# A change to a kernel

A Trainium2 kernel in raw Bass. Each change is traced through the code before it is run; then its result is given, and at the end why.

## The inputs

From the reference program:

~~~python
D_MODEL = 1024
BATCH = 1
SEQ = 512
DEPTH = 1
GLA_HEADS = 4
GLA_DK = 128
GLA_DV = 128
GLA_RANK = 16
GLA_TAU = 16.0
GLA_CHUNK = 64
CONV_CH = D_MODEL // 2
CONV_K = 3
SWA_Q_HEADS = 8
SWA_KV_HEADS = 2
SWA_HEAD_DIM = 64
SWA_WINDOW = 128
D_FF = 2816
FFN_CONV_K = 3
N_BRANCH = 3
EPS = 1e-6
MIX_SIZES = (
    GLA_HEADS * GLA_DK,
    GLA_HEADS * GLA_DK,
    GLA_HEADS * GLA_DV,
    GLA_HEADS * GLA_DV,
    GLA_RANK,
    CONV_CH,
    CONV_CH,
    CONV_CH,
    SWA_Q_HEADS * SWA_HEAD_DIM,
    SWA_KV_HEADS * SWA_HEAD_DIM,
    SWA_KV_HEADS * SWA_HEAD_DIM,
    N_BRANCH * D_MODEL,
)
D_IN_TOTAL = sum(MIX_SIZES)
N_META = 16
D_MIX = 2 * D_MODEL
HG_WIDTH = D_MIX // 2
HG_DK = 128
HG_HEADS = HG_WIDTH // 128
HG_DV = HG_WIDTH // HG_HEADS
HG_KEY = HG_HEADS * HG_DK
HG_CHUNK = 16
M2_WIDTH = D_MIX - HG_WIDTH
M2_HEADDIM = 64
M2_HEADS = M2_WIDTH // M2_HEADDIM
M2_STATE = 128
M2_GROUPS = 2
M2_HPG = M2_HEADS // M2_GROUPS
M2_GN = M2_GROUPS * M2_STATE
M2_CONV = 4
def setup_inputs(seed=0):
    out = dict(first_inputs(seed))
    for name, value in second_inputs(seed + 1).items():
        if name != "x":
            out[name + "_2"] = value
    return out
def setup_inputs(seed=0):
    import zlib
    import numpy as np
    out = dict(_drawn_inputs(seed))
    spreads = {}
    factors = {'gla_b_alpha': 8.0,
     'gla_norm_g': 7.108,
     'swa_sinks': 8.0,
     'g_ffn': 3.373,
     'hg_lb_logits_2': 8.0,
     'hg_norm_w_2': 3.248,
     'm2_conv_b_2': 3.42,
     'm2_d_2': 2.761,
     'ffn_conv_b_2': 4.798}
    for name, (base, spread) in spreads.items():
        noise = np.random.default_rng([zlib.crc32(name.encode()), seed]).standard_normal(out[name].shape)
        drawn = base * np.exp(spread * noise) if base else spread * noise
        out[name] = jnp.asarray(drawn.astype(out[name].dtype))
    for name, factor in factors.items():
        out[name] = (out[name] * factor).astype(out[name].dtype)
    return out
~~~

## The kernel

This version passes the check below. Parts that the changes do not touch are left out, as marked.

~~~python
from contextlib import ExitStack
import numpy as np
import concourse.bass as bass
from concourse import mybir
ALU = mybir.AluOpType
ACT = mybir.ActivationFunctionType
AXX = mybir.AxisListType.X
F32 = mybir.dt.float32
F32R = mybir.dt.float32r
I32 = mybir.dt.int32
P = 128
D = 1024
KD = D // P
SEQ = 512
META = 16
T2 = META + SEQ
BLK = 128
NBLK = SEQ // BLK
BANK = 512
EPS = 1e-6
GLA_H, GLA_C, GLA_RANK, GLA_TAU = 4, 64, 16, 16.0
# ... lines 22 to 26 left out
M2_T, M2_H, M2_G, M2_P = 8, 16, 2, 64
M2_R = 64
# ... lines 29 to 34 left out
GA = KD * GLA_RANK
# ... lines 36 to 59 left out
CONV_NO = {x: n + 1 for n, x in enumerate(CONVS)}
def plan():
# ... lines 62 to 64 left out
    o, at = {}, 0
    for name, n in (("gq", 512), ("gk", 512), ("gv", 512), ("gr", 512), ("ga", 16), ("cx", 512), ("cb", 512),
                    ("cc", 512), ("sq", 512), ("sk", 128), ("sv", 128), ("gates", 3072)):
        o[name] = at
        at += n
# ... lines 70 to 115 left out
GROUP_OF = {(k, i): n for n, (k, i, _) in enumerate(GROUPS)}
# ... lines 117 to 120 left out
END_NO = {u: n + 1 for n, u in enumerate(ENDS)}
# ... lines 122 to 144 left out
    return (USED, T2) if kind in ("oh", "om", "up2", "hg", "mz") else (0, T2)
# ... lines 146 to 158 left out
def u_columns(which, c0, c1):
    return slice(c0 + U_SHIFT[which], c1 + U_SHIFT[which])
# ... lines 161 to 169 left out
def schedule():
    after = {g: [] for g in range(NG)}
# ... lines 172 to 201 left out
    last = GLA_H + HG_H - 1
# ... lines 203 to 205 left out
        after[g].sort(key=lambda s: s[0] == "prep")
# ... lines 207 to 211 left out
    for kind, which in (("wo", "g_ffn"), ("down", "norm1"), ("om", "norm2"), ("down2", "final")):
        at = [(1, k) if kind == "om" else k for k in range(KD)]
        for k in range(KD):
            where = at[min(k + 1, KD - 1)] if kind == "om" else at[k]
# ... lines 216 to 218 left out
        if which == "norm1":
            put(kind, at[-1], ("bounds", 0))
        if which == "norm2":
            put(kind, at[-1], ("add_squares", which))
        put(kind, at[-1], ("norm", which))
    put("up", (2, 0), ("raw_meta", 0))
    for where in [("mb", 0), ("mc", 0)] + SSM_ORDER:
# ... lines 226 to 244 left out
        at = after[GROUP_OF[where]]
        if where[0] == "om":
            at[0:0] = pieces
        else:
            early = [x for x in pieces if x[0] == "silu" and where != ("oh", 2)]
            at[0:0] = early
            at.extend(x for x in pieces if x not in early)
# ... lines 252 to 264 left out
LAST_PARTS = (slice(0, SEQ // 2), slice(SEQ // 2, SEQ))
# ... lines 266 to 288 left out
PART_NO = {g: n + 1 for n, g in enumerate(g for g in range(NG) if GROUPS[g][0] in BOTH)}
# ... lines 290 to 293 left out
def program(nc, weights, w_ga, xT, metaT, params, consts, cmask, w_alpha, outT):
    with ExitStack() as ctx:
        def sb(name, shape, dt=F32, scope=ctx):
            return scope.enter_context(nc.sbuf_tensor(name, shape, dt))
        def sem(name):
            return ctx.enter_context(nc.semaphore(name))
        ps = ctx.enter_context(nc.psum_tensor("ps", [P, 8, BANK], F32))
# ... lines 301 to 311 left out
        pick = sb("pick", [P, M2_H], F32R)
        ac_st = sb("ac_st", [P, T2], F32R)
# ... lines 314 to 319 left out
        minus_low = cst[0:M2_R, 400:401]
# ... lines 321 to 323 left out
        def pc(name, i=0, rows=P):
            return par[0:rows, PCOL[name] + i:PCOL[name] + i + 1]
        def carve(arena):
            at = [0]
            def take(*shape, at_=None):
                n = int(np.prod(shape))
                a = at[0] if at_ is None else at_
                at[0] = max(at[0], a + n)
# ... lines 332 to 337 left out
            return take, at
# ... lines 339 to 360 left out
        take, at = carve(arena1[:, :])
# ... lines 362 to 369 left out
        ga_sb, wal = take(SEQ), take(GLA_H * P)
# ... lines 371 to 380 left out
        take, at = carve(arena2[:, :])
# ... lines 382 to 384 left out
        vf2 = take(T2)
        KC = take(NBLK, (SUB + 1) * BLK)
        kcm = take(2, META)
        qd2, qz2 = take(T2), take(NBLK, BLK)
        h_attn, h_ktok, h_vtok, h_state = (take(NBLK, BLK) for _ in range(4))
        h_am, h_ktm, h_vtm = take(META), take(P), take(P)
# ... lines 391 to 399 left out
        hg_end = at[0]
# ... lines 401 to 405 left out
        m_cols = take(2, NBLK, M2_H, at_=10 * T2)
        m_colm = take(2, M2_H, at_=10 * T2 + 2 * NBLK * M2_H)
        m_a = take(1, at_=10 * T2 + 2 * NBLK * M2_H + 2 * M2_H)
        m_al = take(2, NBLK, at_=10 * T2 + 2 * NBLK * M2_H + 2 * M2_H + 8)
        m_dte = take(2, NBLK, at_=10 * T2 + 2 * NBLK * M2_H + 2 * M2_H + 24)
        m_dec = take(2, NBLK, at_=10 * T2 + 2 * NBLK * M2_H + 2 * M2_H + 32)
        m_dtm = take(2, at_=10 * T2 + 2 * NBLK * M2_H + 2 * M2_H + 40)
# ... lines 413 to 416 left out
        m_btm = take(2, P, at_=o2 + 8 * P)
        m_cb = take(2, NBLK, BLK, at_=o2 + 10 * P)
        m_cbm = take(2, META, at_=10 * T2 + 2 * NBLK * M2_H + 2 * M2_H + 48)
        o2 += 18 * P
        m_x = take(2, T2, at_=o2)
        o2 += 2 * T2
        m_er = take(2, T2, at_=o2)
        o2 += 2 * T2
        m_at = take(2, NBLK, BLK, at_=o2)
        m_atm = take(2, META, at_=o2 + 8 * BLK)
        o2 += 8 * BLK + 2 * META
        m_xt = take(2, NBLK, P, at_=o2)
        m_xtm = take(2, P, at_=o2 + 8 * P)
        o2 += 10 * P
        m_z = [take(T2, at_=i * T2) for i in (6, 9)]
        m_sq = take(2, T2, at_=o2)
        o2 += 2 * T2
        m_st = take(NBLK, P, at_=11 * T2)
        assert max(o2, hg_end) <= N3, (o2, hg_end, N3)
        par_in, cst_in, meta_in, alpha_in = sem("par_in"), sem("cst_in"), sem("meta_in"), sem("alpha_in")
        ga_in, ga_hi_ok, ga_lo_ok, ga_end, ga_ok = (sem("ga_" + x) for x in ("in", "hi", "lo", "end", "ok"))
        first_in, first_hi_ok, first_lo_ok = (sem("first_" + x) for x in ("in", "hi", "lo"))
        gain_in, x_in = sem("gain_in"), [sem(f"x_in{i}") for i in range(KD)]
        w_in = [sem(f"w_in{i}") for i in range(RAW)]
# ... lines 441 to 447 stand in the diff
        half_end, last_ok, last_sq, last_sum, last_rstd = (sem("last_" + x) for x in ("half", "tile", "square", "sum", "root"))
        final_g, final_r, out2_ok = sem("final_gained"), sem("final_root"), sem("out2_ok")
        u_hi_ok, u_lo_ok = sem("u_hi_ok"), sem("u_lo_ok")
        meta_hi_ok, meta_lo_ok = sem("meta_hi_ok"), sem("meta_lo_ok")
        gate2_ok = sem("gate2_ok")
        gain1_ok, gate_ok, up_ok = sem("gain1_ok"), sem("gate_ok"), sem("up_ok")
        out_ok, out_done = sem("out_ok"), sem("out_done")
        tile_lo = sem("tile_lo")
        act_part, silu_ok, f_ok = sem("act_part"), sem("silu_ok"), sem("f_ok")
        negb_ok, lbd_ok, lbe_ok, lb_ok = sem("negb_ok"), sem("lbd_ok"), sem("lbe_ok"), sem("lb_ok")
        pa_ok, sp_ok, cum_ok, exp_ok, ready = (sem(x) for x in ("pa_ok", "sp_ok", "cum_ok", "exp_ok", "ready"))
        sq_hi_ok, sq_lo_ok = sem("head_square_hi"), sem("head_square_lo")
        sc_turned, sc_ok = sem("scores_turned"), sem("scores_ok")
        st_a, st_b, st_c, st_d = sem("st_a"), sem("st_b"), sem("st_c"), sem("st_d")
        attn_ok, tok_ok, state_ok, o_ok, r_ok = (sem(x) for x in ("attn_ok", "tok_ok", "state_ok", "o_ok", "r_ok"))
        sw_s, sw_m, sw_e, sw_p, sw_t, sw_pt, sw_o = (sem(f"swa_{x}") for x in
                                                     ("scores", "max", "exp", "prob", "turned", "probT", "out"))
        sv_t, sv_ok, sw_hi, sw_lo = sem("sv_turned"), sem("sv_ok"), sem("swa_hi"), sem("swa_lo")
        ssm_sem = {x: sem("ssm_" + x) for x in
                   ("rest", "scaled", "dt", "cum", "turned", "stack", "tap", "conv", "cols", "bct", "bt", "cb", "x", "A", "row", "diff", "exp", "alast",
                    "decay", "dte", "xt", "attn", "ce", "B", "state", "C", "y", "gated", "sq", "added", "sum", "r", "v2hi")}
        block = ctx.enter_context(nc.Block())
        def acc(g, rows=P):
            c0, c1 = columns(g)
            return pf[0:rows, base_of(g):base_of(g) + c1 - c0]
# ... lines 473 to 487 left out
        def ga_cols(part):
            v = w_hi[:, SPL - 1, 0:2 * GA].rearrange("p (k two c) -> p k two c", two=2, c=GLA_RANK)
            return v[:, :, part, :]
        ga_raw = w_raw[:, RAW - 1, 0:GA].rearrange("p (k c) -> p k c", c=GLA_RANK)
# ... lines 492 to 506 left out
        def _(sp):
# ... lines 508 to 517 left out
            for s in range(1, SLABS):
# ... lines 519 to 526 left out
                if s == 2:
# ... lines 528 to 530 left out
                    for part in range(2):
                        rows = slice(GLA_RANK * part, GLA_RANK * (part + 1))
                        sp.dma_start(wal[rows, :], w_alpha).then_inc(alpha_in, 16)
                    sp.dma_start(h_res[:, :, 0:META], metaT.rearrange("(k p) t -> p k t", p=P)).then_inc(meta_in, 16)
            n = KD - POOL_TILES
            for part, c in enumerate(LAST_PARTS):
                for k0, k1 in ((3, 5), (5, 7), (7, 8)):
                    sp.wait_ge(out_ok, n * part + k1 - POOL_TILES)
                    sp.dma_start(out_v[:, k0:k1, c], h_res[:, k0:k1, META + c.start:META + c.stop]).then_inc(out_done, 16)
            sp.wait_ge(out_done, 16 * 10)
        @block.gpsimd
        def _(pool):
            def ssm_sq(t):
                if t % 4 == 0 or t == M2_T - 1:
                    return
                pool.wait_ge(ssm_sem["sq"], t + 1)
                if t % 4 > 1:
                    pool.wait_ge(ssm_sem["added"], 3 * (t // 4) + t % 4 - 1)
                total = m_sq[:, t // 4, USED:]
                nc.gpsimd.tensor_tensor(total, total, m_z[t % 2][:, USED:], ALU.add).then_inc(ssm_sem["added"], 1)
            def last_tiles():
                pool.wait_ge(final_g, POOL_TILES)
                for part, c in enumerate(LAST_PARTS):
                    pool.wait_ge(final_r, part + 1)
                    for k in range(POOL_TILES):
                        nc.gpsimd.tensor_tensor(ffn[:, k, c], ffn[:, k, c], r_bc[:, c], ALU.mult).then_inc(out2_ok, 1)
            def second_zeros():
# ... lines 558 to 564 stand in the diff
                if kind == "ssm_sq":
                    ssm_sq(i)
            last_tiles()
        @block.tensor
        def _(pe):
            def mm(out, lhsT, rhs, start=True, stop=True):
                return nc.tensor.matmul(out, lhsT, rhs, start=start, stop=stop)
            def turn(out, x):
                k = x.shape[0]
                return nc.tensor.transpose(out, x, ident[0:k, 0:k])
            def group(g):
                if g == 0:
                    return
                kind, idx, units = GROUPS[g]
                c0, c1 = columns(g)
                if TURN[g]:
                    evacuated(pe, [k for k in range(g) if slot_of(k) == slot_of(g)][-1])
                elif g >= FIRST2:
                    for k in LAST1[g]:
                        evacuated(pe, k)
                if g == FIRST2:
                    pe.wait_ge(meta_lo_ok, 1)
                if g == LAST_UP + 2:
# ... lines 588 to 590 left out
                for n, (_, _, _, op, i) in enumerate(units):
# ... lines 592 to 618 left out
                    if kind == "dt":
                        both = w_hi[:, s % SPL, w:w + 2 * M2_R]
                        if n:
                            for a, b in cuts:
                                mm(out[0:M2_R, a:b], both[:, 0:M2_R], lo[:, a:b], start=False, stop=False)
                        for a, b in cuts:
                            last = mm(out[:, a:b], both, hi[:, a:b], start=(n == 0), stop=(n == len(units) - 1))
                        if n == 0:
                            for a, b in cuts:
                                mm(out[0:M2_R, a:b], both[:, 0:M2_R], lo[:, a:b], start=False, stop=False)
# ... lines 629 to 632 left out
                    for j, (wt, x) in enumerate(((wh, hi), (wl, hi), (wh, lo))):
# ... lines 634 to 642 left out
            def first_groups(_):
# ... lines 644 to 646 left out
                r = GLA_RANK
                for k in range(KD):
                    at = u_columns("g_mix", META, T2)
                    hi, lo = u_hi[:, k, at], u_lo[:, k, at]
# ... lines 651 to 664 left out
                    for j, (wt, x) in enumerate(((wh, hi), (wl, hi), (wh, lo))):
                        last = mm(acc(0), wt, x, start=(k == 0 and j == 0), stop=(k == KD - 1 and j == 2))
                last.then_inc(unit_end, 1)
            def seven_squares():
                pe.wait_ge(sq_added, (KD - 1) * NORMS.index("final") + KD - 2)
                for part, c in enumerate(LAST_PARTS):
# ... lines 671 to 675 left out
            def last_group(_):
# ... lines 677 to 679 left out
                for part, c in enumerate(LAST_PARTS):
                    for n, (_, _, _, _, i) in enumerate(units):
# ... lines 682 to 691 left out
                        wh, wl = w_hi[:, s % SPL, w:w + P], w_lo[:, s % SPL, w:w + P]
                        for j, (wt, x) in enumerate(((wh, hi), (wl, hi), (wh, lo))):
                            last = mm(last_acc(part), wt, x, start=(n == 0 and j == 0), stop=(n == len(units) - 1 and j == 2))
                        if part and u in END_NO:
                            last.then_inc(unit_end, 1)
                    if part == 0:
                        last.then_inc(half_end, 1)
            def norm(which):
                first, n = sums(which)
                pe.wait_ge(zeroed, 1)
                pe.wait_ge(sq_added, (KD - 1) * (NORMS.index(which) + 1))
                if which == "norm1":
                    pe.wait_ge(meta_sum, 1)
                    mm(ps[:, 5, 0:META], ones[:, :], ffn[:, 4, 0:META])
                    mm(ps[:, 6, :], ones[:, :], r_bc[:, 0:SEQ])
                    pe.wait_ge(scaled_sum, 1)
                    mm(ps[:, 7, :], ones[:, :], ffn[:, 0, :]).then_inc(sum_ok, 1)
                    return
                for a, b in halves(n):
                    last = mm(pf[:, first + a:first + b], ones[:, :], r_bc[:, a:b])
                last.then_inc(sum_ok, 1)
            def pre(n):
# ... lines 714 to 722 stand in the diff
                evacuated(pe, GROUP_OF[("gv", n) if gla else ("hi", n - GLA_H)])
                if n:
                    pe.wait_ge(state_ok, n)
                    pe.wait_ge(o_ok, n)
# ... lines 727 to 749 stand in the diff
            def head_b(n):
                gla = n < GLA_H
                kt, vt = (g_ktok, g_vtok) if gla else (h_ktok, h_vtok)
# ... lines 753 to 759 stand in the diff
                if not gla:
                    for b in range(NBLK):
                        last = turn(ps[:, 5, b * BLK:(b + 1) * BLK], h_attn[:, b, :])
                    last.then_inc(sc_turned, 1)
            def head_c(n):
                gla = n < GLA_H
                vt, at_, st, qz = (g_vtok, g_attn, g_state, g_qZ) if gla else (h_vtok, h_attnT, h_state, qz2)
                pe.wait_ge(state_ok, n + 1)
                if not gla:
                    pe.wait_ge(sc_ok, n - GLA_H + 1)
                for b in range(NBLK):
                    out = ps[:, 5, b * BLK:(b + 1) * BLK]
                    inter = not gla or b > 0
                    last = mm(out, vt[:, b, :], at_[:, b, :], stop=not inter)
# ... lines 774 to 780 stand in the diff
                pe.wait_ge(sq_lo_ok, n + 1)
                _, hi, lo = square_parts(n)
                m = 0 if gla else META - USED
                every = ones_r[:, :].broadcast_to((P, P))
                mm(ps[:, 6, :], every, hi[:, m:], stop=False)
                last = mm(ps[:, 6, :], every, lo[:, m:], start=False)
                if not gla:
                    mm(ps[:, 7, 416:418], every, hi[:, 0:m], stop=False)
                    last = mm(ps[:, 7, 416:418], every, lo[:, 0:m], start=False)
                last.then_inc(st_d, 1)
            def swa_v():
                evacuated(pe, GROUP_OF[("sv", 0)])
                for b in range(NBLK):
                    last = turn(ps[:, 4, b * P:(b + 1) * P], s_vf[:, b * P:(b + 1) * P])
                last.then_inc(sv_t, 1)
            def swa_a(n):
                b, th = n // SWA_G, n % SWA_G
                if n == 0:
                    evacuated(pe, GROUP_OF[("sk", 0)])
                    evacuated(pe, GROUP_OF[("sq", SWA_T - 1)])
                    pe.wait_ge(sv_ok, 1)
                else:
                    pe.wait_ge(sw_m, n)
                c0 = SWA_W if b == 0 else 0
                for i in range(2):
                    for g in range(SWA_G):
                        lo = slice(SWA_HD * g, SWA_HD * (g + 1))
# ... lines 808 to 811 left out
            def swa_b(n):
# ... lines 813 to 816 left out
                for t in range(SWA_T):
                    for j in range(1 if b == 0 else 0, 2):
                        col = 6 * BANK + 256 * t + BLK * j
                        last = turn(pf[:, col:col + BLK], s_P[:, t, j * BLK:(j + 1) * BLK])
                last.then_inc(sw_t, 1)
            def swa_c(n):
# ... lines 823 to 826 left out
                for i in range(2):
                    js = range(1 if b == 0 else 0, 2)
                    at = (2 * th + i) * BLK
                    for j in js:
                        for g in range(SWA_G):
                            lo = slice(SWA_HD * g, SWA_HD * (g + 1))
                            last = mm(ps[lo, 3, at:at + BLK], s_vtok[:, b - 1 + j, lo], s_PT[:, 2 * g + i, j, :],
# ... lines 834 to 836 left out
            def ssm_dt():
                pe.wait_ge(S["cum"], 1)
                pe.wait_ge(state_ok, GLA_H + HG_H)
                for i, v in enumerate((ac_t, dt_t)):
                    for b in range(NBLK):
                        turn(ps[:, 4, 64 * i + 16 * b:64 * i + 16 * b + 16],
                             v[0:M2_H, META + b * BLK:META + (b + 1) * BLK])
                    last = turn(ps[0:META, 4, 128 + 16 * i:144 + 16 * i], v[0:M2_H, 0:META])
                last.then_inc(S["turned"], 1)
            def ssm_bc(g):
                pe.wait_ge(S["x"], CONV_NO[("mc", g)])
                pe.wait_ge(S["cols"], 1)
                pe.wait_ge(r_ok, GLA_H + HG_H)
                if g:
                    pe.wait_ge(S["y"], 3)
                    pe.wait_ge(S["state"], 3)
                for b in range(NBLK):
                    cols = slice(META + b * BLK, META + (b + 1) * BLK)
                    turn(ps[:, 4, b * P:(b + 1) * P], m_bc[g][:, cols])
                    mm(ps[:, 5, b * P:(b + 1) * P], m_bc[g][:, cols], m_bc[2 + g][:, cols])
                turn(ps[0:META, 7, 0:128], m_bc[g][:, 0:META])
                mm(ps[0:META, 7, 128:144], m_bc[g][:, 0:META], m_bc[2 + g][:, 0:META]).then_inc(S["bct"], 1)
            def ssm_a(t):
                pe.wait_ge(S["x"], CONV_NO[("mx", t)])
                if t == 0:
                    pe.wait_ge(S["stack"], 1)
                if t in (0, 3):
                    pe.wait_ge(S["bt"], 1 + t // 3)
                    pe.wait_ge(S["cb"], 1 + t // 3)
                if t:
                    pe.wait_ge(S["y"], t)
# ... lines 868 to 887 stand in the diff
            def ssm_c(t):
                pe.wait_ge(S["state"], t + 1)
                pe.wait_ge(S["attn"], t + 1)
                side = [slice(M2_P * i, M2_P * (i + 1)) for i in range(2)]
                for b in range(NBLK):
                    out = [ps[rows, 4, b * P:(b + 1) * P] for rows in side]
                    for i, rows in enumerate(side):
                        mm(out[i], m_xt[:, 0, b, rows], m_at[:, i, b, :], stop=False)
# ... lines 896 to 902 stand in the diff
                pe.wait_ge(S["attn"], 5 if g == 0 else M2_T)
                pe.wait_ge(S["state"], 5 if g == 0 else M2_T)
                parts = [m_sq[:, g, :]]
                if g:
                    pe.wait_ge(S["sq"], M2_T)
                    parts.append(m_z[(M2_T - 1) % 2])
                for out, c0, c1 in ((ps[:, 5, :], META, T2), (ps[:, 6, 384:386], USED, META)):
                    for j, x in enumerate(parts):
                        last = mm(out, ones[:, :], x[:, c0:c1], start=(j == 0), stop=(j == len(parts) - 1))
                last.then_inc(S["sum"], 1)
            def last_norm(which):
                if which == "final":
                    last_square(1)
            stages = {"norm": last_norm, "ga": first_groups, "group": group, "pre": pre, "head_a": head_a, "head_b": head_b,
                      "head_c": head_c, "head_d": head_d, "swa_v": lambda _: swa_v(), "swa_a": swa_a,
                      "swa_b": swa_b, "swa_c": swa_c, "ssm_dt": lambda _: ssm_dt(), "ssm_bc": ssm_bc,
                      "ssm_a": ssm_a, "ssm_b": ssm_b, "ssm_c": ssm_c, "ssm_sum": ssm_sum}
            for kind, i in STEPS:
                if (kind, i) == ("group", NG - 1):
                    last_group(i)
                elif kind in stages:
                    stages[kind](i)
        @block.scalar
        def _(act):
# ... lines 927 to 953 left out
            def group(g):
# ... lines 955 to 991 left out
                elif kind == "dt":
                    exp_ln()
                    f(m_a[0:M2_R, :], pc("a_log", rows=M2_R), ACT.Exp)
                    product_done(act, g)
                    f(lf2[0:M2_R, :], acc(g)[M2_R:P, :], ACT.Copy).then_inc(ssm_sem["rest"], 1)
                elif kind == "mb" and i == 0:
                    b = pc("dt_bias", rows=M2_R)
                    act.wait_ge(ssm_sem["scaled"], 1)
                    f(dt_t[0:M2_R, :], sp[0:M2_R, :], ACT.Relu, bias=b)
                    link(f(sp[0:M2_R, :], sp[0:M2_R, :], ACT.Abs, bias=b))
                    link(f(sp[0:M2_R, :], sp[0:M2_R, :], ACT.Exp, scale=-1.0))
                    f(sp[0:M2_R, :], sp[0:M2_R, :], ACT.Ln, bias=ones[0:M2_R, 0:1]).then_inc(ssm_sem["dt"], 1)
# ... lines 1004 to 1033 left out
            def first_slab(part):
                c = slice(part * PER * UNIT // 2, (part + 1) * PER * UNIT // 2)
# ... lines 1036 to 1106 left out
            def last_norm():
                act.wait_ge(sq_added, (KD - 1) * NORMS.index("final") + KD - 3)
                for part, c in enumerate(LAST_PARTS):
# ... lines 1110 to 1116 left out
                for part, c in enumerate(LAST_PARTS):
# ... lines 1118 to 1135 left out
            def pre(n):
                exp_ln()
                act.wait_ge(pa_ok, n + 1)
# ... lines 1139 to 1156 left out
            def head_a(n):
                act.wait_ge(st_a, n + 1)
                gla = n < GLA_H
                f(g_ktok if gla else h_ktok, ps[:, 5, :].rearrange("p (b t) -> p b t", t=BLK), ACT.Copy)
                last = f(g_vtok if gla else h_vtok, ps[:, 6, :].rearrange("p (b t) -> p b t", t=BLK), ACT.Copy)
                if not gla:
                    act.wait_ge(attn_ok, n + 1)
                    f(h_ktm[0:META, :], ps[0:META, 7, 16:144], ACT.Copy)
                    last = f(h_vtm[0:META, :], ps[0:META, 7, 144:272], ACT.Copy)
# ... lines 1166 to 1170 left out
            def head_c(n):
                gla = n < GLA_H
# ... lines 1173 to 1176 left out
                if gla:
# ... lines 1178 to 1224 left out
            def ssm_bc(g):
# ... lines 1226 to 1230 left out
                f(m_btm[0:META, g, :], ps[0:META, 7, 0:128], ACT.Copy).then_inc(S["bt"], 1)
            def ssm_a(t):
                act.wait_ge(S["A"], t + 1)
                for i in range(2):
# ... lines 1235 to 1238 left out
                    last = f(m_atm[0:META, i, :], ps[0:META, 7, 16 * i:16 * i + 16], ACT.Relu, scale=-1.0,
# ... lines 1240 to 1252 left out
                f(m_atm[0:META], m_atm[0:META], ACT.Exp, scale=-1.0)
# ... lines 1254 to 1283 left out
        def _(dve):
# ... lines 1285 to 1309 left out
            def low_until(until):
                for s in range(low[0], until):
                    n = min(PER, len(UNITS) - PER * s) * UNIT
                    dve.wait_ge(w_hi_ok, s + 1)
                    if s == STEP_SLAB:
                        raw, hi = (t[:, s % k, :].rearrange("p (k c) -> p k c", c=UNIT) for t, k in ((w_raw, RAW), (w_hi, SPL)))
                        tt(hi[:, :, M2_R:], raw[:, :, 0:M2_R], hi[:, :, 0:M2_R], ALU.subtract).then_inc(w_lo_ok, 1)
# ... lines 1317 to 1325 left out
            def first_slab(part):
                c = slice(part * PER * UNIT // 2, (part + 1) * PER * UNIT // 2)
# ... lines 1328 to 1358 left out
            def group(g):
# ... lines 1360 to 1377 left out
                if g == 0:
                    mul(ga_sb[0:2 * GLA_RANK, :], ps[0:2 * GLA_RANK, 6, :], r[0:2 * GLA_RANK, :]).then_inc(ga_ok, 1)
# ... lines 1380 to 1385 left out
                elif kind in ("gv", "hi"):
                    if i:
                        dve.wait_ge(st_a, i if kind == "gv" else GLA_H + i)
                    mul(vf1 if kind == "gv" else vf2, x, r).then_inc(free, 1)
# ... lines 1390 to 1448 left out
                elif kind == "dt":
                    rows = slice(0, M2_R)
                    dve.wait_ge(S["rest"], 1)
                    tt(sp[rows, :], x[rows, :], lf2[rows, :], ALU.add).then_inc(free, 1)
                    dve.wait_ge(free, TURN[g] + 1)
                    mul(sp[rows, :], sp[rows, :], r[rows, :]).then_inc(S["scaled"], 1)
# ... lines 1455 to 1462 left out
            def step_sizes():
                rows = slice(0, M2_R)
                dve.wait_ge(S["dt"], 1)
                V.tensor_scalar(m_a[rows, :], m_a[rows, :], -1.0, None, ALU.mult)
                link(tt(dt_t[rows, :], dt_t[rows, :], sp[rows, :], ALU.add))
                link(V.tensor_scalar(sp[rows, :], dt_t[rows, :], m_a[rows, 0:1], None, ALU.mult))
                V.tensor_tensor_scan(ac_t[rows, :], seg128[rows, :], sp[rows, :], 0.0, ALU.mult, ALU.add)\
# ... lines 1470 to 1493 left out
            def raw(which_k):
# ... lines 1495 to 1500 left out
                at = u_columns(which, c0, c1)
                V.scalar_tensor_tensor(out=u_lo[:, k, at], in0=h_res[:, k, c0:c1], scalar=gain_of(which, k),
                                       in1=u_hi[:, k, at], op0=ALU.mult, op1=ALU.subtract).then_inc(u_lo_ok, 1)
# ... lines 1504 to 1537 left out
            def norm(which):
                if which == "final":
                    for part, c in enumerate(LAST_PARTS):
                        at = slice(META + c.start, META + c.stop)
# ... lines 1542 to 1545 left out
                        tt(h_res[:, KD - 1, at], last_acc(part), h_res[:, KD - 1, at], ALU.add).then_inc(last_ok, 1)
                        dve.wait_ge(last_rstd, part + 1)
                        for k in range(POOL_TILES, KD):
                            scaled(h_res[:, k, at], h_res[:, k, at], pc(which, k), ps[:, 6, c]).then_inc(out_ok, 1)
                if which == "g_mix":
                    dve.wait_ge(par_in, 16)
                    V.memset(g_attn, 0.0)
                    taps = slice(PCOL["m2conv"], PCOL["m2convb"] + 12)
# ... lines 1554 to 1574 left out
            def bc(v, n):
                return v.unsqueeze(len(v.shape)).broadcast_to(tuple(v.shape) + (n,))
            def pre(n):
# ... lines 1578 to 1582 left out
                cum = gcum.rearrange("p (c t) -> p c t", t=GLA_C)
                e = [ge[:, j, :].rearrange("p (c t) -> p c t", t=GLA_C) for j in range(3)]
                tt(e[1], cum, bc(cum[:, :, GLA_C // 2 - 1], GLA_C), ALU.subtract)
                tt(e[2], cum, bc(cum[:, :, GLA_C - 1], GLA_C), ALU.subtract).then_inc(cum_ok, 1)
            def prep(n):
                if n < GLA_H:
# ... lines 1589 to 1595 left out
                    q4, k4 = qf1.rearrange(v, c=2, t=GLA_C), kf1.rearrange(v, c=2, t=GLA_C)
                    eL, eB = ge[:, 2, :].rearrange(v, c=2, t=GLA_C), gcum.rearrange(v, c=2, t=GLA_C)
                    d = eB[:, :, :, GLA_C - 1]
                    mul(g_kL, k4[:, :, 0, :], eL[:, :, 0, :])
                    mul(g_kZ[:, :, GLA_C:], k4[:, :, 1, :], eL[:, :, 1, :])
                    mul(g_qZ[:, :, 0:GLA_C], q4[:, :, 0, :], eB[:, :, 0, :])
                    mul(g_D, d[:, :, 0], d[:, :, 1])
                    link(mul(g_qB, q4[:, :, 1, :], eB[:, :, 1, :]))
                    mul(g_kZ[:, :, 0:GLA_C], g_kL, bc(d[:, :, 1], GLA_C))
                    mul(g_qZ[:, :, GLA_C:], g_qB, bc(d[:, :, 0], GLA_C))
# ... lines 1606 to 1621 left out
                if i == 0:
                    dve.wait_ge(cleared, 1)
                half_mul(qd2, q2[n % 2], e2[:, 0, :])
                link(mul(kcm[:, 0, :], k2[:, 0:META], e2[:, 1, 0:META]))
                mul(kcm[:, 1, :], kcm[:, 0, :], e2[:, 0, META - 1:META].broadcast_to((P, META)))
# ... lines 1627 to 1632 left out
                mul(qz2.rearrange("p b t -> p (b t)").rearrange("p (c t) -> p c t", t=HG_C),
                    qd2[:, META:T2].rearrange("p (c t) -> p c t", t=HG_C), bc(h_lead, HG_C))
# ... lines 1635 to 1655 left out
            def scores_kept(n):
                gla = n < GLA_H
                dve.wait_ge(st_a, n + 1)
                m4 = (msk[:, 0:P] if gla else below).unsqueeze(1).broadcast_to((P, NBLK, BLK))
                last = V.copy_predicated(g_attn if gla else h_attn, m4,
                                         ps[:, 4, :].rearrange("p (b t) -> p b t", t=BLK))
                if not gla:
                    last = V.copy_predicated(h_am[0:META, :], msk[0:META, 0:META], ps[0:META, 7, 0:16])
                last.then_inc(attn_ok, 1)
            def head_b(n):
                gla = n < GLA_H
                dve.wait_ge(st_b, n + 1)
                st, dd = (g_state, g_D) if gla else (h_state, h_D)
                if gla:
# ... lines 1670 to 1672 left out
                first = 1 if gla else 0
# ... lines 1674 to 1685 left out
            def head_v(n):
                gla = n < GLA_H
                dve.wait_ge(r_ok, n + 1)
                i = n if gla else n - GLA_H
                o, r, gate = (g_o, g_osq, g_gate[:, i % 2, :]) if gla else (
                    h_o[:, USED:], h_or[:, USED:], h_gate[:, i % 2, USED:])
                hi, lo = (y_hi[:, i, :], y_lo[:, i, :]) if gla else (v_hi[:, i, :], v_lo[:, i, :])
                link(V.scalar_tensor_tensor(out=o, in0=o, scalar=pc("gla_norm" if gla else "hg_norm", i), in1=r,
# ... lines 1694 to 1706 left out
                    return v.rearrange("p (g t) -> p g t", g=SWA_G)
                sink = pairs(par[:, PCOL["sinks"]:PCOL["sinks"] + SWA_G * SWA_T])[:, :, 2 * th:2 * th + 2]
                link(tt(pairs(s_small[:, 0, :]), pairs(s_small[:, 0, :]), sink, ALU.max))
                V.tensor_scalar(s_small[:, 1, :], s_small[:, 0, :], -1.0, None, ALU.mult)
                tt(pairs(s_small[:, 2, :]), sink, pairs(s_small[:, 0, :]), ALU.subtract).then_inc(sw_m, 1)
                dve.wait_ge(sw_e, n + 1)
                link(tt(s_small[:, 5, :], s_small[:, 3, :], s_small[:, 4, :], ALU.add))
                link(V.reciprocal(s_small[:, 5, :], s_small[:, 5, :]))
                mul(s_P[:, :, c0:], s_P[:, :, c0:], bc(s_small[:, 5, :], 256 - c0)).then_inc(sw_p, 1)
            def swa_c(n):
                b, th = n // SWA_G, n % SWA_G
                to = slice(8 + 2 * th, 10 + 2 * th)
                dve.wait_ge(sw_o, n + 1)
                x = ps[:, 3, 2 * th * BLK:2 * (th + 1) * BLK].rearrange("p (t c) -> p t c", c=BLK)
                hi = y_hi[:, to, b * BLK:(b + 1) * BLK]
                link(V.tensor_copy(hi, x))
                tt(y_lo[:, to, b * BLK:(b + 1) * BLK], x, hi, ALU.subtract).then_inc(sw_lo, 1)
            def ssm_dt(_):
                V.tensor_copy(pick[:, :], cst[:, 384:400])
                link(V.tensor_copy(ac_hi[0:M2_R, :], ac_t[0:M2_R, :]))
                dve.wait_ge(S["turned"], 1)
                V.scalar_tensor_tensor(out=ac_st[0:M2_R, :], in0=ac_hi[0:M2_R, :], scalar=minus_low, in1=ac_t[0:M2_R, :],
                                       op0=ALU.mult, op1=ALU.add).then_inc(S["stack"], 1)
# ... lines 1730 to 1735 stand in the diff
                V.copy_predicated(m_cb[:, g], m4, ps[:, 5, :].rearrange("p (b t) -> p b t", t=BLK))
                V.copy_predicated(m_cbm[0:META, g, :], msk[0:META, 0:META], ps[0:META, 7, 128:144])\
                    .then_inc(S["cb"], 1)
            def ssm_a(t):
                g, h0 = t // 4, 2 * t
                rm = slice(0, META)
                dve.wait_ge(S["A"], t + 1)
                dve.wait_ge(S["cols"], 1)
                dve.wait_ge(S["row"], t + 1)
                for i in range(2):
                    tt(m_dtm[rm, i:i + 1], ps[rm, 7, 16 * i + 15:16 * i + 16], m_colm[rm, 0, h0 + i:h0 + i + 1],
                       ALU.subtract)
                tt(m_dte, m_al, m_cols[:, 0, :, h0:h0 + 2].rearrange("p b i -> p i b"), ALU.subtract)\
                    .then_inc(S["diff"], 1)
                for i in range(2):
                    mul(m_er[:, i, META:T2], m_er[:, i, META:T2], m_bc[2 + g][:, META:T2])
                xt = ps[:, 6, :].rearrange("p (b i d) -> p b i d", b=NBLK, i=2)
                xtm = ps[rm, 7, 32:160].rearrange("p (i d) -> p i d", i=2)
                split = "p b (i d) -> p b i d"
                mul(m_xt[:, 0].rearrange(split, i=2), xt, bc(m_cols[:, 1, :, h0:h0 + 2], M2_P))
                mul(m_xtm[rm, 0, :].rearrange("p (i d) -> p i d", i=2), xtm, bc(m_colm[rm, 1, h0:h0 + 2], M2_P))
                dve.wait_ge(S["exp"], t + 1)
                mul(m_dte, m_dte, m_cols[:, 1, :, h0:h0 + 2].rearrange("p b i -> p i b"))
                link(mul(m_dtm[rm, :], m_dtm[rm, :], m_colm[rm, 1, h0:h0 + 2]))
                mul(m_xt[:, 1].rearrange(split, i=2), xt, bc(m_dte.rearrange("p i b -> p b i"), M2_P))
                mul(m_xtm[rm, 1, :].rearrange("p (i d) -> p i d", i=2), xtm, bc(m_dtm[rm, :], M2_P))\
                    .then_inc(S["xt"], 1)
            def ssm_am(t):
                g, rm = t // 4, slice(0, META)
                dve.wait_ge(S["decay"], t + 1)
                for i in range(2):
                    mul(m_at[:, i], m_at[:, i], m_cb[:, g])
                    last = mul(m_atm[rm, i, :], m_atm[rm, i, :], m_cbm[rm, g, :])
                last.then_inc(S["attn"], 1)
            def ssm_b(t):
                dve.wait_ge(S["B"], t + 1)
                link(V.tensor_copy(m_st[:, 0, :], ps[:, 7, 160:288]))
                for b in range(NBLK - 1):
                    for i in range(2):
                        c = slice(M2_P * i, M2_P * (i + 1))
# ... lines 1776 to 1783 left out
                madd(m_y[:, t, 0:META], m_x[:, t % 2, 0:META], pc("m2d", t), ps[:, 7, 288:304]).then_inc(S["y"], 1)
            def ssm_gate(t):
                dve.wait_ge(act_part, PART_NO[GROUP_OF[("mz", t)]])
                gate = m_z[t % 2][:, USED:]
                link(twice_silu(gate, full[:, t % 2, USED:], gate))
                dve.wait_ge(S["y"], t + 1)
                half_mul(m_y[:, t, USED:], m_y[:, t, USED:], gate).then_inc(S["gated"], 1)
            def ssm_v2(t):
                dve.wait_ge(S["v2hi"], t + 1)
                V.scalar_tensor_tensor(out=v_lo[:, t, :], in0=m_y[:, t, USED:], scalar=pc("m2norm", t), in1=v_hi[:, t, :],
                                       op0=ALU.mult, op1=ALU.subtract).then_inc(tile_lo, 1)
            stages = {"ga_parts": ga_parts, "first_slab": first_slab, "raw": raw, "raw_meta": raw_meta, "slab": lambda s: low_until(s + 1), "square": square, "add_squares": add_squares, "norm": norm, "bounds": bounds, "second_start": second_start, "group": group, "pre": pre, "prep": prep, "prep_sum": prep_sum, "head_a": head_a, "head_b": head_b,
                      "square_low": square_low, "head_d": head_d, "head_v": head_v, "hf_fin": hf_fin, "low": low_weights, "ssm_out": lambda m: om_add((0, m)), "ssm_am": ssm_am, "swa_a": swa_a, "swa_c": swa_c, "ssm_dt": ssm_dt,
                      "ssm_bc": ssm_bc, "ssm_a": ssm_a, "ssm_b": ssm_b, "ssm_c": lambda t: None if t == 6 else ssm_c(t), "ssm_gate": ssm_gate,
                      "ssm_v2": ssm_v2, "ssm_zero": ssm_zero, "taps": conv1, "silu": conv2}
            for kind, i in STEPS:
                if kind in stages:
                    V.drain()
                    stages[kind](i)
def constants():
    c = np.zeros((P, CW + SEQ), np.float32)
    c[:, 0:128] = np.eye(P)
    i, j = np.arange(P)[:, None], np.arange(2 * SWA_W)[None, :]
# ... lines 1807 to 1813 stand in the diff
    c[:, 404 + T2:CW] = (t >= 1) & ((t < META) | ((t - META) % BLK != 0))
    c[:, CW:] = (np.arange(SEQ) % GLA_C != 0)
    mask = (np.arange(P)[:, None] <= np.arange(P)[None, :]).astype(np.int32)
    return c, np.ascontiguousarray(np.concatenate([mask, mask.T], 1))
def lay_out(a):
    def rows_of(name, k):
        if name == "w_swa_o":
            return np.r_[k * SWA_HD:(k + 1) * SWA_HD, (k + SWA_T) * SWA_HD:(k + SWA_T + 1) * SWA_HD]
        return slice(k * P, (k + 1) * P)
    def cols_of(col):
        if isinstance(col, tuple):
            return np.r_[col[0]:col[0] + SWA_HD, col[1]:col[1] + SWA_HD]
        return slice(col, col + P)
    w = np.zeros((SLABS, P, PER * UNIT), np.float32)
    for u, (name, k, col, _, _) in enumerate(UNITS):
        m = a[name][0][rows_of(name, k), cols_of(col)]
        if name == "w_in_2" and col == 6656:
            m = np.concatenate([m] * 4, 1)
        w[u // PER, :, UNIT * (u % PER):UNIT * (u % PER) + m.shape[1]] = m
    p = np.zeros((P, NPAR), np.float32)
    def put(name, v):
        p[:, PCOL[name]:PCOL[name] + v.shape[1]] = v
    def tiles(v):
# ... lines 1837 to 1839 left out
    for name, v in (("g_mix", a["g_mix"][0]), ("g_ffn", a["g_ffn"][0]), ("b_alpha", a["gla_b_alpha"][0]),
# ... lines 1841 to 1844 left out
                    ("m2d", np.repeat(a["m2_d_2"][0], M2_P))):
# ... lines 1846 to 1851 left out
    put("sinks", np.broadcast_to(a["swa_sinks"][0][None, :], (P, 8)))
    for r in range(0, M2_R, M2_H):
        p[r:r + M2_H, PCOL["dt_bias"]] = a["m2_dt_bias_2"][0]
        p[r:r + M2_H, PCOL["a_log"]] = a["m2_a_log_2"][0]
# ... lines 1856 to 1858 left out
    ga = a["w_in"][0][:, 2048:2048 + GLA_RANK].reshape(KD, P, GLA_RANK).transpose(1, 0, 2).reshape(P, KD * GLA_RANK)
    return {"weights": w, "w_ga": np.ascontiguousarray(ga), "xT": np.ascontiguousarray(a["x"][0].T), "metaT": np.ascontiguousarray(a["meta_tokens_2"].T),
            "params": p, "consts": c, "cmask": mask, "w_alpha": np.ascontiguousarray(a["gla_w_alpha"][0])}
def kernel(**inputs):
    import concourse.bacc as bacc
    from concourse.bass_utils import run_bass_kernel_spmd
    arrays = lay_out({k: np.asarray(v) for k, v in inputs.items()})
# ... lines 1866 to 1871 left out
    return np.ascontiguousarray(r.results[0]["outT"].T)[None]
~~~

## The check

Each version is built for the chip and then run in the instruction-level simulator with its race detector on. The run must end, and the outputs must be finite and agree with the reference within bounds. A version can fail by a data race, a semaphore race, a deadlock, NaN or inf, wrong values, a read of memory that it has not written, or a refusal by the build. The simulator fills memory that was never written with NaN and refuses most reads of bytes that still belong to an earlier tile. The race detector takes semaphore waits and drains, with what follows from them, as order. Queue order serves between TensorE's matmuls and transposes, except in the row-tile case below; on another engine it does not order a compute instruction's write after an earlier compute instruction's read, whatever the distance. It also counts as data races, when nothing orders them, two engines on one PSUM bank and 32-partition quadrant, reads included; two matmuls from different row tiles of one tiling mode into one bank and quadrant; and two Pool instructions in which different Q7 cores both read or both write the same 16 partitions, the cores being counted from each operand's start partition. A wait on an engine's compute instruction covers its earlier compute instructions. Most reads of SBUF or PSUM bytes last written under another tensor's name are refused, padding included.

## Change 1, to the kernel above

~~~diff
--- before.py
+++ after.py
@@ -441,7 +441,7 @@
         w_hi_ok, w_lo_ok, unit_end = sem("w_hi_ok"), sem("w_lo_ok"), sem("unit_end")
         acc_free = [sem(f"acc_free{i}") for i in range(SLOTS1 + SLOTS2 + SLOTS3)]
         dve_chain, act_chain, zeroed = sem("dve_chain"), sem("act_chain"), sem("zeroed")
-        cleared = sem("second_cleared")
+        cleared, padded = sem("second_cleared"), sem("gla_padded")
         sq_ok, sq_added, sum_ok, rstd_ok = sem("sq_ok"), sem("sq_added"), sem("sum_ok"), sem("rstd_ok")
         sq2_ok, sq2_added, meta_sq, meta_sum = sem("sq2_ok"), sem("sq2_added"), sem("meta_sq"), sem("meta_sum")
         first_rstd, scaled_sum = sem("first_rstd"), sem("scaled_sum")
@@ -558,7 +558,14 @@
                 product_done(pool, GROUP_OF[("down", KD - 1)])
                 nc.gpsimd.memset(KC, 0.0)
                 nc.gpsimd.memset(h_attn, 0.0)
+                nc.gpsimd.memset(h_ktm, 0.0)
+                nc.gpsimd.memset(h_vtm, 0.0)
+                nc.gpsimd.memset(ac_st[M2_R:P, :].bitcast(F32), 0.0)
                 nc.gpsimd.memset(h_am, 0.0).then_inc(cleared, 1)
+            for rows in (slice(2 * GLA_RANK, 4 * GLA_RANK), slice(4 * GLA_RANK, P)):
+                nc.gpsimd.memset(wal[rows, :], 0.0)
+                last = nc.gpsimd.memset(ga_sb[rows, :], 0.0)
+            last.then_inc(padded, 1)
             for kind, i in STEPS:
                 if (kind, i) == ("second_start", 4):
                     second_zeros()
@@ -714,9 +721,10 @@
                 if n == 0:
                     pe.wait_ge(ga_ok, 1)
                     pe.wait_ge(alpha_in, 32)
+                    pe.wait_ge(padded, 1)
                 else:
                     pe.wait_ge(sp_ok, n)
-                mm(ps[:, 7, :], wal[0:2 * GLA_RANK, n * P:(n + 1) * P], ga_sb[0:2 * GLA_RANK, :]).then_inc(pa_ok, 1)
+                mm(ps[:, 7, :], wal[:, n * P:(n + 1) * P], ga_sb).then_inc(pa_ok, 1)
             def head_a(n):
                 pe.wait_ge(ready, n + 1)
                 gla = n < GLA_H
@@ -727,23 +735,28 @@
                     pe.wait_ge(r_ok, n)
                 if n == 0:
                     pe.wait_ge(cst_in, 48)
-                for b in range(NBLK):
-                    at = b * BLK
-                    if gla:
-                        c = GLA_C
+                starts = [b * BLK for b in range(NBLK)]
+                if gla:
+                    c = GLA_C
+                    for at in starts:
                         mm(ps[:, 4, at:at + c], kf1[:, at:at + BLK], qf1[:, at:at + c])
+                    for b, at in enumerate(starts):
                         mm(ps[0:c, 4, at + c:at + BLK], g_kL[:, b, :], g_qB[:, b, :])
                         mm(ps[c:BLK, 4, at + c:at + BLK], kf1[:, at + c:at + BLK], qf1[:, at + c:at + BLK])
+                    for b, at in enumerate(starts):
                         turn(ps[:, 5, at:at + BLK], g_kZ[:, b, :])
+                    for at in starts:
                         last = turn(ps[:, 6, at:at + BLK], vf1[:, at:at + BLK])
-                    else:
+                else:
+                    for b, at in enumerate(starts):
                         for c in range(SUB):
                             q0, n_k = META + at + HG_C * c, HG_C * (c + 1)
                             mm(ps[HG_C * c:n_k, 4, at:at + n_k], qd2[:, q0:q0 + HG_C], KC[:, b, c * BLK:c * BLK + n_k])
+                    mm(ps[0:META, 7, 0:16], kcm[:, 0, :], qd2[:, 0:META])
+                    for b, at in enumerate(starts):
                         turn(ps[:, 5, at:at + BLK], KC[:, b, SUB * BLK:(SUB + 1) * BLK])
-                        last = turn(ps[:, 6, at:at + BLK], vf2[:, META + at:META + at + BLK])
-                if not gla:
-                    mm(ps[0:META, 7, 0:16], kcm[:, 0, :], qd2[:, 0:META])
+                    for at in starts:
+                        turn(ps[:, 6, at:at + BLK], vf2[:, META + at:META + at + BLK])
                     turn(ps[0:META, 7, 16:144], kcm[:, 1, :])
                     last = turn(ps[0:META, 7, 144:272], vf2[:, 0:META])
                 last.then_inc(st_a, 1)
@@ -753,7 +766,7 @@
                 pe.wait_ge(tok_ok, n + 1)
                 pe.wait_ge(attn_ok, n + 1)
                 if not gla:
-                    mm(ps[:, 7, 272:400], h_ktm[0:META, :], h_vtm[0:META, :])
+                    mm(ps[:, 7, 272:400], h_ktm, h_vtm)
                 for b in range(NBLK - 1):
                     last = mm(ps[:, 4, b * BLK:(b + 1) * BLK], kt[:, b, :], vt[:, b, :])
                 last.then_inc(st_b, 1)
@@ -774,7 +787,7 @@
                     if inter:
                         last = mm(out, st[:, b, :], qz[:, b, :], start=False)
                 if not gla:
-                    last = mm(ps[:, 7, 400:416], h_vtm[0:META, :], h_am[0:META, :])
+                    last = mm(ps[:, 7, 400:416], h_vtm, h_am)
                 last.then_inc(st_c, 1)
             def head_d(n):
                 gla = n < GLA_H
@@ -868,20 +881,18 @@
                     pe.wait_ge(S["state"], t)
                 if t == 5:
                     pe.wait_ge(S["r"], 1)
+                every = [pick[:, 2 * t + i:2 * t + i + 1].broadcast_to((P, P)) for i in range(2)]
                 for i in range(2):
-                    rows, h = slice(32 * i, 32 * i + 2 * M2_H), 2 * t + i
-                    mm(ps[:, 4 + i, :], pick[rows, h:h + 1].broadcast_to((2 * M2_H, P)), ac_st[rows, META:T2])
+                    mm(ps[:, 4 + i, :], every[i], ac_st[:, META:T2])
                 for i in range(2):
-                    rows, h = slice(0, 2 * M2_H), 2 * t + i
-                    mm(ps[0:META, 7, 16 * i:16 * i + 16], pick[rows, h:h + 1].broadcast_to((2 * M2_H, META)),
-                       ac_st[rows, 0:META])
+                    mm(ps[:, 7, 16 * i:16 * i + 16], every[i], ac_st[:, 0:META])
                 for b in range(NBLK):
                     turn(ps[:, 6, b * P:(b + 1) * P], m_x[:, t % 2, META + b * BLK:META + (b + 1) * BLK])
                 turn(ps[0:META, 7, 32:160], m_x[:, t % 2, 0:META]).then_inc(S["A"], 1)
             def ssm_b(t):
                 g = t // 4
                 pe.wait_ge(S["xt"], t + 1)
-                mm(ps[:, 7, 160:288], m_btm[0:META, g, :], m_xtm[0:META, 1, :])
+                mm(ps[:, 7, 160:288], m_btm[:, g, :], m_xtm[:, 1, :])
                 for b in range(NBLK - 1):
                     last = mm(ps[:, 6, b * P:(b + 1) * P], m_bt[:, g, b, :], m_xt[:, 1, b, :])
                 last.then_inc(S["B"], 1)
@@ -896,7 +907,7 @@
                     for i, rows in enumerate(side):
                         mm(out[i], m_st[:, b, rows], m_er[:, i, META + b * BLK:META + (b + 1) * BLK], start=False)
                 for i, rows in enumerate(side):
-                    last = mm(ps[rows, 7, 288:304], m_xtm[0:META, 0, rows], m_atm[0:META, i, :])
+                    last = mm(ps[rows, 7, 288:304], m_xtm[:, 0, rows], m_atm[:, i, :])
                 last.then_inc(S["C"], 1)
             def ssm_sum(g):
                 pe.wait_ge(S["added"], 3 + 2 * g)
@@ -1730,6 +1741,9 @@
             def ssm_zero(_):
                 V.memset(m_cb, 0.0)
                 V.memset(m_cbm, 0.0)
+                V.memset(m_btm, 0.0)
+                V.memset(m_xtm, 0.0)
+                V.memset(m_atm, 0.0)
             def ssm_bc(g):
                 dve.wait_ge(S["bct"], g + 1)
                 m4 = msk[:, 0:P].unsqueeze(1).broadcast_to((P, NBLK, BLK))
@@ -1807,7 +1821,7 @@
     dist = SWA_W + i - j
     c[:, 128:384] = np.where((dist >= 0) & (dist < SWA_W), -dist, -1e32)
     rows = np.arange(P)[:, None]
-    c[:, 384:400] = rows % M2_H == np.arange(M2_H)[None, :]
+    c[:, 384:400] = (rows % M2_H == np.arange(M2_H)[None, :]) & (rows < 2 * M2_H)
     c[:, 400:401] = -1.0 * (rows % 32 >= M2_H)
     t = np.arange(T2)
     c[:, 404:404 + T2] = (t % HG_S != 0)
~~~

### Trace

1. Hunks in order.
- H1: new semaphore `padded`.
- H2: Pool `second_zeros` adds memsets of `h_ktm`, `h_vtm` and `ac_st[64:128]` through `.bitcast(F32)`. At the start of Pool, rows 32:64 and 64:128 of `wal` and `ga_sb` are zeroed, then `padded` +1.
- H3: PE `pre` waits on `padded` and contracts over all 128 rows into bank 7.
- H4: `head_a` is regrouped by bank (4, 5, 6; in the other branch the bank 7 matmul comes right after bank 4 and the two bank 7 transposes last), with the same operands.
- H5, H6: `head_b` and `head_c` read `h_ktm`, `h_vtm`, `h_am` on 128 rows.
- H7: `ssm_a` reads `pick` and `ac_st` on 128 rows, and the bank 7 output widens to 128 partitions. `ssm_b` reads `m_btm`, `m_xtm` whole.
- H8: `ssm_c` reads `m_xtm`, `m_atm` whole.
- H9: DVE `ssm_zero` adds memsets of `m_btm`, `m_xtm`, `m_atm`.
- H10: `pick` constants are zero from row 32 up.

2. Pool padding at start. The trips are rows 32:64 and rows 64:128. The four memsets are writes only, issued back to back. Can two different Q7 cores write the same 16 partitions? With cores counted from each operand's start, rows 32:64 use cores 0-1 and rows 64:128 use cores 0-3. `wal` and `ga_sb` in one trip share a start, so the same core has the same partitions. The two trips cover disjoint partitions. The DMAs into `wal` cover rows 0:16 and 16:32, and DVE writes `ga_sb[0:32]`; both are disjoint from the padding. `padded` sits on the last memset, and a wait on it covers the earlier ones. No overlap remains.

3. Later Pool work against the padding. `second_zeros` starts at partition 0, so core 2 writes rows 32:48 of arena2 while core 0 wrote rows 32:48 of arena1 earlier. Between them stands `product_done(pool, GROUP_OF[("down", KD - 1)])`, a wait on PE. PE passed `pe.wait_ge(padded, 1)` in `pre(0)`, long before the down groups. The order follows through these two waits.

4. `pre`. For n=0 the waits are `ga_ok` 1, `alpha_in` 32 and `padded` 1. lhsT `wal[:, 0:128]` is [128,128], rhs `ga_sb` is [128,512], and the output is 512 fp32, one bank. Rows 32:128 give 0×0, so the sum is unchanged. For n=3 the columns are 384:512, inside `GLA_H * P`, all zeroed under the arena's name.

5. Neighbours inside `second_zeros`. The new sequence is `KC`, `h_attn`, `h_ktm`, `h_vtm` (start 0), then `ac_st[M2_R:P, :]` (start 64), then `h_am` (start 0). Counted from the start partition, the `ac_st` memset gives core 0 partitions 64:80, core 1 80:96, core 2 96:112 and core 3 112:128. The `h_vtm` memset before it gives partitions 64:80 to core 4, and the `h_am` memset after it does the same. No wait or drain stands between these three instructions. The only wait in the function is `product_done` at the top, and the only increment is on `h_am`. Is this the case the check names? Two Pool instructions have different cores both writing partitions 64:80: core 4 in `h_vtm`, core 0 in `ac_st`. The rule speaks of partitions, not bytes. The Trainium skill, GPSIMD Engine Reference, states that consecutive Pool instructions are no barrier between Q7 cores, so queue order does not close it. The earlier memsets of the passing code all start at 0 and never meet this case. The pair is an unordered access by the check's rule, on every schedule, at `("second_start", 4)`.

6. Operand legality of that memset. It targets SBUF on Pool, starts at partition 64, and spans 64 partitions of 4-byte elements. `ac_st` is declared F32R and feeds an F32R matmul, while this write views it as F32. The Trainium skill does not say whether the build refuses such a producer. If it does, the refusal comes before step 5.

7. Readers of the second zeros. ACT writes `h_ktm[0:META]` and `h_vtm[0:META]` after `st_a`. That follows `ready`, and DVE `prep` holds `dve.wait_ge(cleared, 1)`, so the writes come after the memsets. `head_b` reads [128,128]×[128,128] after `tok_ok`. `head_c` reads [128,128]×[128,16] with `h_am`, already zeroed whole. Rows 16:128 stay zero across heads, so the values match.

8. `head_a` reorder. Every matmul has start and stop set and contracts over 128 rows, so there is no accumulation and no row tile, and the bit-clearing order does not matter. The outputs are the same columns as before. `last` is the final `turn` in both branches and carries `st_a`. No wait was removed. The bank 7 matmul moves earlier, but it still follows the waits at the top of the function.

9. `ssm_a` values. For t=0, h is 0 and 1; for t=7, h is 14 and 15, inside 16 columns. `pick` now selects rows h and 16+h only. Rows 0:16 of `ac_st` hold `ac_t`-based hi terms and rows 16:32 the remainder through `minus_low`, and rows 32:64 repeat them. The old i=1 read rows 32:64, the same numbers. Rows 64:128 are zero times zero, written before `cleared`, which DVE waited on ahead of `S["stack"]`. The sums agree, and the row-tile split is gone.

10. Wider bank 7 output. `ps[:, 7, 0:32]` now writes all four quadrants at `ssm_a`. The nearest earlier readers of bank 7 on quadrants 1-3 are the `tensor_copy` of 160:288 (`S["state"]` t), the `madd` of 288:304 (`S["y"]` t) and the head stages. The printed waits cover the first two. `ssm_dt` and `ssm_bc` hold `state_ok` and `r_ok` at `GLA_H + HG_H`, which order the head readers earlier on PE.

11. `ssm_zero`. Its place in `STEPS` is in omitted lines, as is the starting `o2`. Each stage begins with `V.drain()`. ACT writes `m_btm[0:META]` after `bct` and `m_atm[0:META]` after `S["A"]`. Whether these follow the DVE memsets, and whether the memsets overlap live head buffers, rests on those omitted lines. PE `ssm_a` at t=0 waits on `S["cb"]`, a DVE increment that follows `m_cb` being zeroed in the same stage, which orders `m_atm` and `m_xtm`. `m_btm` against ACT stays open.

12. Weighing. Steps 2-4 and 7-10 close. Step 6 is a possible build refusal with no support in printed lines. Step 11 is a possible race later in the run. Step 5 is certain by the check's wording and arrives first in the run: the start-64 memset of `ac_st` sits unordered between start-0 memsets. The forecast is a data race on Pool.

Verdict before the run: it fails with a data race (chance of passing: 22 in 100).

### Result

The version failed with a data race.

~~~text
RaceCondition: Serialization hazard (Pool instruction with Q7 core 4 writing SBUF partitions 64-79 then Pool instruction with Q7 core 0 writing SBUF partitions 64-79): the earlier instruction is Pool instruction #12 and engine Pool is only synchronized with Pool instructions through #8 when the current instruction issues; two Q7 cores both reading, or both writing, the same 16 SBUF partitions at the same time can corrupt data and hang the Pool engine (seen on trn2 hardware). Make the Pool engine wait for the earlier instruction's completion before it issues the current one.
Earlier instruction:
I-649 :  PL Memset out=[dt.float32@arena2_set+12160:[[18368, 128], [1, 128]]] mode=Const constant=0 
Current instruction:
I-650 :  PL Memset out=[dt.float32@ac_st_set+33792:[[528, 64], [1, 528]]] mode=Const constant=0 
~~~

## Trying a fix

Step 5 found this fault: I-649 is the `h_vtm` memset, core 4 on partitions 64-79; I-650 is `ac_st[M2_R:P, :]`, core 0 there. `h_am` repeats it. Starting the `ac_st` memset at partition 0 mends both pairs without a wait; the start-32 and start-64 pads stay disjoint.

~~~diff
--- before.py
+++ after.py
@@ -561,5 +561,5 @@
                 nc.gpsimd.memset(h_ktm, 0.0)
                 nc.gpsimd.memset(h_vtm, 0.0)
-                nc.gpsimd.memset(ac_st[M2_R:P, :].bitcast(F32), 0.0)
+                nc.gpsimd.memset(ac_st[:, :].bitcast(F32), 0.0)
                 nc.gpsimd.memset(h_am, 0.0).then_inc(cleared, 1)
             for rows in (slice(2 * GLA_RANK, 4 * GLA_RANK), slice(4 * GLA_RANK, P)):
~~~

All six memsets of `second_zeros` now start at partition 0, so each core keeps its own 16 partitions through them. Rows 0:64 of `ac_st` are newly zeroed; DVE writes them in `ssm_dt`, long after `prep` waits on `cleared`, so that order holds. No space or count changes. The remaining risk is step 11: where `ssm_zero` stands against head buffers and the ACT write of `m_btm` rests on left-out lines. A pass is likelier than not. Chance of passing: 80 in 100.

The patched version passed the check.

The run confirms that the start-0 `ac_st` memset removes the race and hides no second fault that the check finds; the patched version was not run on a chip. The patch cures the fault, since each core now keeps its own partitions through all six memsets. It adds no wait and gives up no part of the change; the price is zeroing rows 0:64 of `ac_st`, which DVE overwrites later. No other printed place needs mending.

## Why change 1 failed

The rule comes from the check: two Pool instructions in which different Q7 cores both read or both write the same 16 partitions, the cores being counted from each operand's start, must have an order between them; here both write. The bytes need not overlap, and here the two memsets touch different tensors. Before the change, the `KC`, `h_attn` and `h_am` memsets all started at partition 0, so each 16 partitions kept one core. The message reports corruption and hangs seen on trn2.

The trace in hindsight. Step 5 decided it, and its account holds; its citation covers only the missing barrier between Q7 cores. The result settles step 6: the build accepted the F32 view of `ac_st`. The patched version differs only in that memset, so step 11's open `m_btm` ordering raised no race in the simulator. Step 11 rested on left-out lines, as did the "long before the down groups" order in step 3 and the increments of `state_ok` and `r_ok` in step 10.

To carry over. When a change adds a Pool instruction whose operand starts at a partition other than its Pool neighbours' start, count the Q7 cores from each start and look for 16 partitions that two different cores both read or both write with no wait or drain that orders the two instructions. Disjoint bytes do not clear the pair in this check.
